# The tail of the second feed-forward layer: its last down chunk, the final normalisation and the output stores, with the weight slots of the last chunk in both layers

A Trainium2 kernel in Tile, reviewed for correctness before it was run.

## The reference

~~~python
import jax, jax.numpy as jnp
from jax import lax
import numpy as np
D_MODEL = 1024
BATCH = 1
SEQ = 512
DEPTH = 2
N_MIXERS = 2
N_MLA_LAYERS = (DEPTH + 1) // 2
N_SGU_LAYERS = DEPTH // 2
MLA_HEADS = 8
QK_NOPE_DIM = 128
QK_ROPE_DIM = 64
QK_HEAD_DIM = QK_NOPE_DIM + QK_ROPE_DIM
V_HEAD_DIM = 128
Q_LORA_RANK = 256
KV_LORA_RANK = 128
ROPE_THETA = 10000.0
Q_BLOCK = 128
SGU_CHUNK = 128
SGU_WIDTH = 2 * D_MODEL
SGU_GROUPS = 8
SGU_GROUP_DIM = SGU_WIDTH // SGU_GROUPS
FFN_HIDDEN = 4 * D_MODEL
NORM_EPS = 1e-6
LN_EPS = 1e-5
kernel_name = "hybrid_mla_chunked_sgu_trunk"
def rms_norm(x, g):
    xf = x.astype(jnp.float32)
    y = xf * lax.rsqrt(jnp.mean(xf * xf, axis=-1, keepdims=True) + NORM_EPS)
    return (y * g.astype(jnp.float32)).astype(x.dtype)
def layer_norm(x, g, b):
    xf = x.astype(jnp.float32)
    mu = jnp.mean(xf, axis=-1, keepdims=True)
    var = jnp.mean(jnp.square(xf - mu), axis=-1, keepdims=True)
    y = (xf - mu) * lax.rsqrt(var + LN_EPS)
    return (y * g.astype(jnp.float32) + b.astype(jnp.float32)).astype(x.dtype)
def apply_rope(x, cos, sin):
    x1, x2 = jnp.split(x.astype(jnp.float32), 2, axis=-1)
    out = jnp.concatenate([x1 * cos - x2 * sin, x2 * cos + x1 * sin], axis=-1)
    return out.astype(x.dtype)
def mla_mixer(h, positions, w_dkv, q_norm, kv_norm, w_uq, w_ukv, w_o):
    B, S, _ = h.shape
    lat = h @ w_dkv
    c_q, c_kv, k_rope = jnp.split(lat, [Q_LORA_RANK, Q_LORA_RANK + KV_LORA_RANK], axis=-1)
    c_q = rms_norm(c_q, q_norm)
    c_kv = rms_norm(c_kv, kv_norm)
    q = (c_q @ w_uq).reshape(B, S, MLA_HEADS, QK_HEAD_DIM)
    q_nope, q_rope = jnp.split(q, [QK_NOPE_DIM], axis=-1)
    kv = (c_kv @ w_ukv).reshape(B, S, MLA_HEADS, QK_NOPE_DIM + V_HEAD_DIM)
    k_nope, v = jnp.split(kv, [QK_NOPE_DIM], axis=-1)
    inv_freq = ROPE_THETA ** (-jnp.arange(0, QK_ROPE_DIM, 2, dtype=jnp.float32) / QK_ROPE_DIM)
    ang = positions.astype(jnp.float32)[..., None] * inv_freq
    cos, sin = jnp.cos(ang), jnp.sin(ang)
    q_rope = apply_rope(q_rope, cos[:, :, None, :], sin[:, :, None, :])
    k_rope = apply_rope(k_rope, cos, sin)
    nb = S // Q_BLOCK
    qn_b = q_nope.reshape(B, nb, Q_BLOCK, MLA_HEADS, QK_NOPE_DIM).transpose(1, 0, 2, 3, 4)
    qr_b = q_rope.reshape(B, nb, Q_BLOCK, MLA_HEADS, QK_ROPE_DIM).transpose(1, 0, 2, 3, 4)
    key_idx = jnp.arange(S)
    scale = QK_HEAD_DIM ** -0.5
    def attend(args):
        qn, qr, blk = args
        s = (jnp.einsum('bqhd,bkhd->bhqk', qn, k_nope)
             + jnp.einsum('bqhr,bkr->bhqk', qr, k_rope))
        s = s.astype(jnp.float32) * scale
        q_idx = blk * Q_BLOCK + jnp.arange(Q_BLOCK)
        causal = key_idx[None, :] <= q_idx[:, None]
        s = jnp.where(causal[None, None], s, -jnp.inf)
        p = jax.nn.softmax(s, axis=-1).astype(v.dtype)
        return jnp.einsum('bhqk,bkhd->bqhd', p, v)
    o = lax.map(attend, (qn_b, qr_b, jnp.arange(nb)))
    o = o.transpose(1, 0, 2, 3, 4).reshape(B, S, MLA_HEADS * V_HEAD_DIM)
    return o @ w_o
def chunked_sgu_mixer(h, w_in, ln_g, ln_b, w_spatial, b_spatial, w_out):
    B, S, _ = h.shape
    z = jax.nn.gelu(h @ w_in, approximate=False)
    u, v = jnp.split(z, 2, axis=-1)
    v = layer_norm(v, ln_g, ln_b)
    nc = S // SGU_CHUNK
    vg = v.reshape(B, nc, SGU_CHUNK, SGU_GROUPS, SGU_GROUP_DIM)
    w_causal = jnp.tril(w_spatial)
    mixed = (jnp.einsum('gts,bcsgd->bctgd', w_causal, vg)
             + b_spatial.T[None, None, :, :, None])
    v = mixed.reshape(B, S, SGU_WIDTH)
    return (u * v) @ w_out
def sq_relu_mlp(h, w_up, w_down):
    return jnp.square(jax.nn.relu(h @ w_up)) @ w_down
def setup_inputs(seed: int = 0) -> dict:
    key = jax.random.key(seed)
    ks = jax.random.split(key, 24)
    f32 = jnp.float32
    def nrm(k, shape, fan_in, gain=1.0):
        return jax.random.normal(k, shape, f32) * (gain * fan_in ** -0.5)
    def gain(k, shape):
        return 1.0 + 0.02 * jax.random.normal(k, shape, f32)
    x = jax.random.normal(ks[0], (BATCH, SEQ, D_MODEL), f32)
    offset = jax.random.randint(ks[1], (BATCH, 1), 0, 1024, dtype=jnp.int32)
    positions = offset + jnp.arange(SEQ, dtype=jnp.int32)[None, :]
    return {
        "x": x,
        "positions": positions,
        "norm_mix": gain(ks[2], (DEPTH, D_MODEL)),
        "norm_ffn": gain(ks[3], (DEPTH, D_MODEL)),
        "final_norm": gain(ks[4], (D_MODEL,)),
        "mla_w_dkv": nrm(ks[5], (N_MLA_LAYERS, D_MODEL, Q_LORA_RANK + KV_LORA_RANK + QK_ROPE_DIM), D_MODEL),
        "mla_q_norm": gain(ks[6], (N_MLA_LAYERS, Q_LORA_RANK)),
        "mla_kv_norm": gain(ks[7], (N_MLA_LAYERS, KV_LORA_RANK)),
        "mla_w_uq": nrm(ks[8], (N_MLA_LAYERS, Q_LORA_RANK, MLA_HEADS * QK_HEAD_DIM), Q_LORA_RANK),
        "mla_w_ukv": nrm(ks[9], (N_MLA_LAYERS, KV_LORA_RANK, MLA_HEADS * (QK_NOPE_DIM + V_HEAD_DIM)), KV_LORA_RANK),
        "mla_w_o": nrm(ks[10], (N_MLA_LAYERS, MLA_HEADS * V_HEAD_DIM, D_MODEL), MLA_HEADS * V_HEAD_DIM),
        "sgu_w_in": nrm(ks[11], (N_SGU_LAYERS, D_MODEL, 2 * SGU_WIDTH), D_MODEL),
        "sgu_ln_g": gain(ks[12], (N_SGU_LAYERS, SGU_WIDTH)),
        "sgu_ln_b": 0.02 * jax.random.normal(ks[13], (N_SGU_LAYERS, SGU_WIDTH), f32),
        "sgu_w_spatial": nrm(ks[14], (N_SGU_LAYERS, SGU_GROUPS, SGU_CHUNK, SGU_CHUNK), SGU_CHUNK, 0.5),
        "sgu_b_spatial": gain(ks[15], (N_SGU_LAYERS, SGU_GROUPS, SGU_CHUNK)),
        "sgu_w_out": nrm(ks[16], (N_SGU_LAYERS, SGU_WIDTH, D_MODEL), SGU_WIDTH),
        "ffn_w_up": nrm(ks[17], (DEPTH, D_MODEL, FFN_HIDDEN), D_MODEL),
        "ffn_w_down": nrm(ks[18], (DEPTH, FFN_HIDDEN, D_MODEL), FFN_HIDDEN),
    }
def reference(x, positions, norm_mix, norm_ffn, final_norm,
              mla_w_dkv, mla_q_norm, mla_kv_norm, mla_w_uq, mla_w_ukv, mla_w_o,
              sgu_w_in, sgu_ln_g, sgu_ln_b, sgu_w_spatial, sgu_b_spatial, sgu_w_out,
              ffn_w_up, ffn_w_down):
    for i in range(DEPTH):
        h = rms_norm(x, norm_mix[i])
        j = i // N_MIXERS
        if i % N_MIXERS == 0:
            x = x + mla_mixer(h, positions, mla_w_dkv[j], mla_q_norm[j], mla_kv_norm[j],
                              mla_w_uq[j], mla_w_ukv[j], mla_w_o[j])
        else:
            x = x + chunked_sgu_mixer(h, sgu_w_in[j], sgu_ln_g[j], sgu_ln_b[j],
                                      sgu_w_spatial[j], sgu_b_spatial[j], sgu_w_out[j])
        h = rms_norm(x, norm_ffn[i])
        x = x + sq_relu_mlp(h, ffn_w_up[i], ffn_w_down[i])
    return rms_norm(x, final_norm)
_first_inputs = setup_inputs
def setup_inputs(seed=0):
    import zlib
    import numpy as np
    out = dict(_first_inputs(seed))
    spreads = {}
    factors = {'norm_mix': 5.074,
     'final_norm': 8.456,
     'mla_q_norm': 8.0,
     'mla_kv_norm': 8.0,
     'sgu_ln_g': 64.0,
     'sgu_ln_b': 64.0,
     'sgu_b_spatial': 24.692,
     'norm_ffn': 8.0}
    for name, (base, spread) in spreads.items():
        noise = np.random.default_rng([zlib.crc32(name.encode()), seed]).standard_normal(out[name].shape)
        drawn = base * np.exp(spread * noise) if base else spread * noise
        out[name] = __import__('jax').numpy.asarray(drawn.astype(out[name].dtype))
    for name, factor in factors.items():
        out[name] = (out[name] * factor).astype(out[name].dtype)
    return out
_narrow_inputs = setup_inputs
def setup_inputs(seed=0):
    out = dict(_narrow_inputs(seed))
    wider = {'final_norm': 3.28, 'sgu_ln_g': 5.85, 'sgu_ln_b': 5.62, 'sgu_b_spatial': 5.1}
    for name, times in wider.items():
        mean = out[name].mean()
        out[name] = (mean + times * (out[name] - mean)).astype(out[name].dtype)
    return out
_drawn_inputs = setup_inputs
def setup_inputs(seed=0):
    import zlib
    import numpy as np
    out = dict(_drawn_inputs(seed))
    spreads = {}
    factors = {}
    for name, (base, spread) in spreads.items():
        noise = np.random.default_rng([zlib.crc32(name.encode()), seed]).standard_normal(out[name].shape)
        drawn = base * np.exp(spread * noise) if base else spread * noise
        out[name] = __import__('jax').numpy.asarray(drawn.astype(out[name].dtype))
    for name, factor in factors.items():
        out[name] = (out[name] * factor).astype(out[name].dtype)
    return out
~~~

## The kernel before

This version passed the check below.

Parts that the change does not touch are left out, as marked.

~~~python
import math
from contextlib import ExitStack, contextmanager
from fractions import Fraction
import concourse.bass as bass
import concourse.tile as tile
from concourse import mybir
from concourse._compat import with_exitstack
from concourse.masks import make_identity
F32 = mybir.dt.float32
F32R = mybir.dt.float32r
I32 = mybir.dt.int32
AF = mybir.ActivationFunctionType
ALU = mybir.AluOpType
PSUM = bass.MemoryType.PSUM
P = 128
T = 512
NT = T // P
D = 1024
KD = D // P
NH = 8
RQ = 256
RKV = 128
SGW = 2048
EPS = 1e-6
LN_EPS = 1e-5
SCALE = 192.0 ** -0.5
NEG = -1.0e30
WARM = 14
MAGIC = 1.5 * 2.0 ** 23
ORDERED = (
    mybir.EngineType.PE, mybir.EngineType.Activation, mybir.EngineType.DVE, mybir.EngineType.Pool,
)
VECS = (
# ... lines 34 to 46 left out
def trunk(ctx: ExitStack, tc: tile.TileContext, a):
    nc = tc.nc
    pers = ctx.enter_context(tc.tile_pool(name="pers", bufs=1))
    gxp = ctx.enter_context(tc.tile_pool(name="gxp", bufs=8))
    wp = ctx.enter_context(tc.tile_pool(name="wp", bufs=3))
    sp = ctx.enter_context(tc.tile_pool(name="sp", bufs=16))
    psp = ctx.enter_context(tc.tile_pool(name="psp", bufs=8, space=PSUM))
    count = [0]
    def nm(s):
        count[0] += 1
        return f"{s}_{count[0]}"
    fixed = [None]
    def psum():
        if fixed[0] is not None:
            return fixed[0]()
        return psp.tile([P, T], F32, tag="ps", name=nm("ps"))
    scratch = []
    @contextmanager
    def stage(n):
        with tc.tile_pool(name=nm("tp"), bufs=n) as p:
# ... lines 67 to 69 left out
    def raw_tile(shape, name="wr"):
        return wp.tile(list(shape), F32, tag="wr", name=nm(name), bufs=2)
    def tmp(shape=(P, T), tag="t", **kw):
        return scratch[-1].tile(list(shape), F32, tag=tag, name=nm(tag), **kw)
    def small(n=NT):
        return sp.tile([P, max(n, 2)], F32, tag=f"s{n}", name=nm("s"))[:, 0:n]
    def pair(pool, tag, bufs=None, n=T):
        kw = {} if bufs is None else {"bufs": bufs}
        h = pool.tile([P, n], F32R, tag=tag, name=nm("h"), **kw)
        l = pool.tile([P, n], F32R, tag=tag, name=nm("l"), **kw)
        return h, l
    def mm3(out, l, r, start, stop, terms=(0, 1, 2), **kw):
        (lh, ll), (rh, rl) = l, r
        for t in terms:
# ... lines 84 to 87 left out
    def gpair(t=None):
        if t is None:
            t = gxp.tile([P, 4, T // 2], F32R, tag="g", name=nm("g"))
        t = t.rearrange("p k n -> p (k n)")
        return t[:, 0:T], t[:, T : 2 * T]
    def low(eng, l, src, h):
        return eng.tensor_sub(l, src, h.bitcast(F32))
    def split(hl, src, eng=None):
        nc.scalar.copy(hl[0], src)
        low(eng or nc.vector, hl[1], src, hl[0])
# ... lines 98 to 112 left out
    def wtiles(n1, n2, shift=0):
        return tuple(
            wp.tile([P, 2112], F32R, tag=t, name=nm(t))[:, shift : shift + n1 * n2].rearrange(
# ... lines 116 to 119 left out
    def unit(src, n1, n2):
        raw = raw_tile((P, n1, n2), "wr")
        nc.sync.dma_start(raw, src)
        return split(wtiles(n1, n2), raw)
    def wview(w, r0, rows, c0, cols):
        return w[r0 : r0 + rows, c0 : c0 + cols].rearrange("(k p) c -> p k c", p=P)
    @contextmanager
    def in_order():
# ... lines 128 to 135 left out
        for i in traced[at:]:
            if i.engine in ORDERED:
                if i.engine in before:
                    tc.add_manual_dep(
# ... lines 140 to 151 left out
    ident = pers.tile([P, P], F32, name="ident")
    make_identity(nc, ident)
    ones = pers.tile([P, P], F32, name="ones")
    nc.vector.memset(ones, 1.0)
    ones_r = pers.tile([P, P], F32R, name="ones_r")
    nc.scalar.copy(ones_r, ones)
    G = pers.tile([P, P], F32, name="G")
# ... lines 159 to 162 left out
    x = pers.tile([P, NT, D], F32, name="x")
# ... lines 164 to 178 left out
    def diagonals(r):
# ... lines 180 to 184 left out
        return dg.rearrange("p i q -> p (i q)")
    def row_form(dg, parts=False):
        ps = psum()
        if not parts:
# ... lines 189 to 196 left out
    class Norm:
        def __init__(self, late):
            self.sums = sp.tile([P, NT, 2], F32, tag="ss", name=nm("ss"), bufs=8)
# ... lines 200 to 206 left out
        def square(self, i, u):
# ... lines 208 to 211 left out
            )
        def mean(self):
            for iu in self.left:
                self.square(*iu)
# ... lines 216 to 223 left out
    H = T // 2
    G6 = []
    def four(dtype=F32R):
        return gxp.tile([P, 4, H], dtype, tag="g", name=nm("g"))
# ... lines 228 to 232 left out
    class Quarters:
        def __init__(self, key, base, first=0):
            self.halves = (first, 1 - first)
            self.g = [gcol(key, base + k) for k in range(KD)]
        def row(self, k):
            return self.halves[k] * 512
        def turn(self, e, lo, hi):
            for k in range(4):
# ... lines 241 to 245 left out
                )
        def first(self):
            self.a11, self.a21, s3 = [four(F32) for _ in range(3)]
            self.turn(0, self.a11, self.a21)
            self.A11 = split((four(), four()), self.a11)
            nc.vector.tensor_sub(s3, self.a11, self.a21)
            self.S3 = split((four(), four()), s3)
        def rest(self, a12, a22, n1):
            self.turn(1, a12, a22)
            stt = nc.vector.scalar_tensor_tensor
# ... lines 256 to 270 left out
    NC = len(cuts) - 1
# ... lines 272 to 274 left out
    latents = lp.enter_context(tc.tile_pool(name="latents", bufs=1))
    cq = [pair(latents, "c", 6) for _ in range(2)]
    ckv = pair(latents, "c", 6)
    mask = latents.tile([P, T], F32, name="mask")
    sin, cos, ang, aab = (
        latents.tile([P, NT, 32], F32, name=t) for t in ("sin", "cos", "ang", "aab")
    )
    with tc.tile_pool(name="start", bufs=1) as stp:
        rows = stp.tile([nrow, P], F32, name="rows")
        nc.sync.dma_start(rows, a["vecs"])
        posi = stp.tile([NT, P], I32, name="posi")
        invf = stp.tile([P, 32], F32, name="invf")
        xsrc = a["x"].rearrange("b (i p) d -> p (b i) d", p=P)
        draw = []
        for c in range(NC):
# ... lines 290 to 292 left out
            t = stp.tile([P, n, 448], F32, name=f"draw{c}")
# ... lines 294 to 298 left out
        posf = stp.tile([NT, P], F32, name="posf")
        def angles():
            def stile(s):
                return stp.tile([P, NT, 32], F32, tag="ang", name=nm(s), bufs=6)
# ... lines 303 to 306 left out
            C = _two_pi_pieces()
# ... lines 308 to 329 left out
            ):
                part = stp.tile([P, NT, 32], F32, tag="part", name=nm("part"), bufs=13)
# ... lines 332 to 382 left out
        sums = stp.tile([P, NC, NT], F32, name="sums")
        def x_squares(c):
            n = cuts[c + 1] - cuts[c]
            for i in range(NT):
                junk = stp.tile([P, n * P], F32, tag=f"sq{n}", name=nm("sq"), bufs=2)
# ... lines 388 to 400 left out
        pos = stp.tile([P, NT], F32, name="pos")
# ... lines 402 to 455 left out
    with tc.tile_pool(name="att", bufs=1) as att:
        wuq = a["mla_w_uq"][0].rearrange("(k p) (h c) -> p k h c", p=P, h=NH)
        def uq_part(c0, c1):
            n = c1 - c0
            raw = raw_tile((P, 2, NH, n), "wq")
            for k in range(2):
                nc.sync.dma_start(raw[:, k], wuq[:, k, :, c0:c1])
            return split(wtiles(2, NH * n), raw.rearrange("p k h c -> p k (h c)"))
        def chained(sq, n, scale):
            st = tok_sums(sq)
            m = small()
# ... lines 467 to 470 left out
            r = inv_sqrt(m)
            def rest():
                r2 = small()
                nc.vector.scalar_tensor_tensor(
# ... lines 475 to 478 left out
        def rope(eng, src, n, cs, sn, dst, new=tmp):
            s4 = src.rearrange("p n (e f) -> p n e f", e=2)
            A, B = new((P, n, 2, 32)), new((P, n, 2, 32))
# ... lines 482 to 489 left out
        def stack():
            return att.tile([P, 4, 2, 64], F32R, tag="pt", name=nm("st"), bufs=10)
# ... lines 492 to 527 left out
        qr = [att.tile([P, T], F32R, tag="qo", name=nm("qr"), bufs=13) for _ in range(NH)]
# ... lines 529 to 566 left out
        def k_tile(shape=(P, NT, 64)):
            return att.tile(list(shape), F32, tag="kr", name=nm("kr"), bufs=4)
        def k_rope_tr():
            for v in range(2):
# ... lines 571 to 576 left out
                t = att.tile([P, T], F32R, name=f"krT{v}")
# ... lines 578 to 666 left out
        def scores(h):
# ... lines 668 to 675 left out
            for i in range(NT):
# ... lines 677 to 692 left out
                p = att.tile([P, n], F32, tag=f"p{i}", name=nm("p"), bufs=1)
# ... lines 694 to 718 left out
        O = {}
# ... lines 720 to 731 left out
        wo = a["mla_w_o"][0]
        def project(h0, u, after=None, cut=1):
            raw = raw_tile((P, 4, 512), "wr")
            nc.sync.dma_start(raw, wview(wo, h0 * P, 512, u * 512, 512))
# ... lines 736 to 740 left out
            def piece(i):
                ps = psum()
                isl = slice(i * P, (i + 1) * P)
                for k in range(4):
                    oh, ol = O[h0 + k]
                    mm3(ps, (oh[:, isl], ol[:, isl]), (wh[:, k, :], wl[:, k, :]), k == 0, k == 3)
                nc.vector.tensor_add(x[:, i, us], x[:, i, us], ps)
                if after is not None:
                    after(i, u)
            return (
                [lambda k=k: part(k) for k in range(0, 4, cut)],
                [lambda i=i: piece(i) for i in range(NT)],
            )
        norm = Norm(1)
        def after(i, u):
            norm.add(i, u)
        waiting = []
        def go(n):
            for _ in range(min(n, len(waiting))):
                waiting.pop(0)()
        splits = []
        def sgo(n):
            for _ in range(min(n, len(splits))):
                splits.pop(0)()
        def pgo(h):
            if h >= 4 and not splits:
                go(1)
        scores(0)
# ... lines 769 to 775 left out
        for h in range(NH):
            if h in (3, 5):
                parts, pieces = project(0, (h - 3) // 2, cut=2)
                splits += parts
                waiting += pieces
            probs_tr(h)
            first, second = (keys, query) if h in (1, 3) else (query, keys)
            if 1 <= h and h + 2 < NH:
                first(h + 2)
            if h + 1 < NH:
                scores(h + 1)
# ... lines 787 to 795 left out
        go(8)
        gx0 = Quarters("norm_ffn", 0)
        for u in range(2):
            parts, pieces = project(4, u, after, 4)
            if u == 1:
                pieces.insert(2, gx0.first)
            for f in parts + pieces:
                f()
    lp.close()
    g6 = ctx.enter_context(tc.tile_pool(name="g6", bufs=1))
    G6.extend(g6.tile([P, 4, H], F32R, name=f"g6_{k}") for k in range(6))
    class Slots:
        def __init__(self, tiles):
            self.free = list(tiles)
        def get(self):
            return self.free.pop(0)
        def get_but(self, others):
            k = next((k for k, t in enumerate(self.free) if not any(t is o for o in others)), 0)
            return self.free.pop(k)
        def put(self, t):
            self.free.append(t)
    def load(t, src):
        nc.sync.dma_start(t, src)
    def add(t, src):
        nc.gpsimd.dma_start(t, src, accum_op=ALU.add)
    def ffn(layer, xq, norm, pool, after=None, last=None, mid=None):
        w_up, w_dn = a["ffn_w_up"][layer], a["ffn_w_down"][layer]
        r2, nr2 = small(), small()
        shared = [raw_tile((P, 4, 512)) for _ in range(2)]
        raws = Slots(
            shared + [pool.tile([P, 4, 512], F32, name=nm("wb")) for _ in range(4)]
        )
        squares = Slots([pool.tile([P, 4, H], F32, name=nm("sq")) for _ in range(7)])
        banks = [psum() for _ in range(8)]
        spare = []
        def next_spare():
            spare.append(spare.pop(0))
            return spare[-1]
        fixed[0] = next_spare
        spare += banks[4:8]
        def up(c):
            def w(i, k):
                return wview(w_up, xq.row(k), 512, c * 1024 + i * 512, 512)
            s, sq, acc = {}, {}, {}
            X, YZ = banks[0:2], banks[2:4]
            acc = {"X": X, "Y": YZ, "Z": YZ if c else banks[4:6]}
            def fetch(name, i, k):
                s[name] = raws.get()
                load(s[name], w(i, k))
            def w11():
                fetch("b", 0, 0)
                return "b"
            def w12():
                fetch("c", 0, 1)
                return "c"
            def p1():
                fetch("a", 1, 0)
                add(s["a"], w(1, 1))
                return "a"
# ... lines 855 to 863 left out
            def w22():
                fetch("c", 1, 1)
                return "c"
            def both(name, f):
                if name not in sq:
                    sq[name] = squares.get()
                for j in range(2):
# ... lines 871 to 875 left out
            def plus(name, sums):
                both(name, lambda t, j: nc.vector.tensor_add(t, t, pv(acc[sums][j])))
            def square(name, scale):
                t = sq[name]
                nc.scalar.activation(t, t, AF.Relu, scale=scale)
                nc.scalar.activation(t, t, AF.Square)
            def end1():
                keep("a11", "X")
            def end2():
                plus("a11", "Z")
                square("a11", 1.0)
            def end5():
                keep("a22", "Y")
            def end6():
                keep("a21", "X")
            def end7():
                plus("a22", "X")
                square("a22", -1.0)
            def end3():
                plus("a21", "Y")
                square("a21", 1.0)
            def end4():
                both("a12", lambda t, j: nc.scalar.activation(
                    t, pv(acc["X"][j]), AF.Relu, scale=-1.0))
                nc.scalar.activation(sq["a12"], sq["a12"], AF.Square)
            def item(weights, right, sums, first, end, free=False):
                ww = []
                def prepare():
                    name = weights()
                    ww.extend(split(wtiles(4, 512, 16), s[name]))
                    if free:
                        raws.put(s.pop(name))
                def go():
                    r = getattr(xq, right)
                    for m in range(4):
                        ms = slice(m * P, (m + 1) * P)
                        out = acc[sums][m // 2][:, (m % 2) * H : (m % 2 + 1) * H]
                        for k in range(4):
                            mm3(
                                out, (ww[0][:, k, ms], ww[1][:, k, ms]),
                                (r[0][:, k, :], r[1][:, k, :]),
                                first and k == 0 and m % 2 == 0, k == 3, skip_group_check=True,
                            )
                    end()
# ... lines 920 to 927 left out
            if c == 0:
                begin = m1[1]
                def first():
                    begin()
                    three = [squares.get() for _ in range(3)]
                    xq.rest(*three)
                    for t in three:
                        squares.put(t)
                    nc.vector.reciprocal(r2, norm.mean())
                    nc.vector.tensor_scalar(
                        out=nr2, in0=r2, scalar1=-1.0, scalar2=None, op0=ALU.mult
                    )
                return [(m1[0], first), m5, m2, m6, m7, m3, m4], sq
            return [m1, m2, m5, m6, m7, m3, m4], sq
        def accumulate(i, u, ps, r):
# ... lines 943 to 946 left out
        def down(c, sq):
            alone = c == 3
            def w(k, u):
                return wview(w_dn, c * 1024 + k * 512, 512, u * 512, 512)
            s = {}
            acc = {"X": banks[4:6], "Y": banks[6:8], "Z": banks[2:4] if alone else banks[6:8]}
            def fetch(name, k, u):
                s[name] = raws.get_but(shared if alone else ())
                load(s[name], w(k, u))
            def w11():
                fetch("f" if alone else "a", 0, 0)
                if alone:
                    fetch("a", 0, 1)
                    add(s["a"], w(0, 0))
                return "f" if alone else "a"
            def w21():
                fetch("c", 1, 0)
                return "c"
            def p1():
                if not alone:
                    add(s["a"], w(0, 1))
                return "a"
            def w22():
                fetch("b", 1, 1)
                return "b"
            def p2():
                return "a"
            def p3():
                add(s["b"], w(0, 1))
                return "b"
            def p4():
                add(s["a"], w(1, 0))
                return "a"
            def n1():
                sq["n1"] = squares.get()
                nc.vector.tensor_sub(sq["n1"], sq["a22"], sq["a21"])
                nc.vector.tensor_sub(sq["a21"], sq["a11"], sq["a21"])
                return "n1"
            def s4():
                for t, src in (("a11", "n1"), ("a12", "a12")):
                    nc.vector.scalar_tensor_tensor(
                        out=sq[t], in0=sq[src], scalar=-1.0, in1=sq["a11"],
                        op0=ALU.mult, op1=ALU.subtract,
                    )
                squares.put(sq.pop("n1"))
                return "a12"
            def item(
                left, weights, sums, first, then, free=False, free_left=False, late=None, mid=None,
            ):
                w = []
                def prepare():
                    name = weights()
                    q = left()
                    w.append(split(
                        tuple(
                            pool.tile([P, 4, H], F32R, tag="q", name=nm("q"), bufs=4)
# ... lines 1003 to 1005 left out
                    if free_left:
                        squares.put(sq.pop(q))
                    w.append(split(wtiles(4, 512), s[name]))
                    if free:
                        raws.put(s.pop(name))
                    if late is not None:
                        late()
                def go():
                    l, r = w
                    for b in range(2):
                        bs = slice(b * P, (b + 1) * P)
                        for k in range(4):
                            mm3(
                                acc[sums][b], (l[0][:, k, bs], l[1][:, k, bs]),
                                (r[0][:, k, :], r[1][:, k, :]),
                                first and k == 0, k == 3, skip_group_check=True,
                            )
                        if b == 0 and mid is not None:
                            mid()
                    it, u, r, done = then
                    for b in range(2):
                        i = it * 2 + b
                        accumulate(i, u, acc[sums][b], r)
                        if done and c == 3 and after is not None:
                            after(i, u)
                return prepare, go
            def t2():
                nc.vector.tensor_add(s["a"], s["a"], s["b"])
            return [
                item(lambda: "a11", w11, "X", True, (0, 0, r2, False), alone),
                item(lambda: "a12", w21, "Z", True, (0, 0, r2, True), True),
                item(n1, p1, "Y", True, (1, 1, nr2, False)),
                item(s4, w22, "Y", False, (0, 1, nr2, False), False, True, t2),
                item(lambda: "a11", p2, "X", False, (0, 1, nr2, True), False, True),
                item(lambda: "a21", p3, "X", False, (1, 1, nr2, True), True, True),
                item(
                    lambda: "a22", p4, "X", False, (1, 0, r2, True), True, True,
                    mid=mid if alone else None,
                ),
            ]
        work, sq = up(0)
        for c in range(1, 4):
            ups, new = up(c)
            for p, q in zip(ups, down(c - 1, sq)):
                work += [p, q]
            sq = new
        n_mixed = len(work)
        if last is None:
            work += down(3, sq)
        ahead = 2
        for prepare, _ in work[:ahead]:
            prepare()
        for j, (_, go) in enumerate(work):
            if j == 1:
                spare[:] = banks[6:8]
            if j == 7:
                spare[:] = []
            if j == n_mixed:
                spare[:] = banks[0:2]
            go()
            if j + ahead < len(work):
                work[j + ahead][0]()
        if last is not None:
            spare[:] = banks
            last(
                r2,
                [
                    split(
                        (four(), four()) if n < 2 else tuple(
                            pool.tile([P, 4, H], F32R, tag="q", name=nm("q"), bufs=4)
                            for _ in range(2)
                        ), sq[t],
                    )
                    for n, t in enumerate(("a11", "a12", "a21", "a22"))
                ],
            )
        fixed[0] = None
    norm1 = Norm(0)
    gx1 = Quarters("norm_mix", KD, 1)
    with stage(1), tc.tile_pool(name="ffn0", bufs=1) as fp:
        ffn(0, gx0, norm, fp, norm1.add, None, gx1.first)
    norm2 = Norm(0)
    gx2 = Quarters("norm_ffn", KD, 1)
    with stage(1), tc.tile_pool(name="sgu", bufs=1) as sg:
        w_in, w_out = a["sgu_w_in"][0], a["sgu_w_out"][0]
        wt = sg.tile([P, 8, P], F32, name="wt")
        Bt = sg.tile([P, 16, P], F32, name="Bt")
        v = [sg.tile([P, NT, 1024], F32, name=nm("v")) for _ in range(2)]
        stats = sg.tile([P, P], F32, name="stats")
        st = stats[:, 0:96].rearrange("p (i c e) -> p i c e", i=NT, c=4)
        mv = stats[:, 96:104].rearrange("p (i e) -> p i e", e=2)
        names = ("a11", "a12", "a21", "a22")
        u0 = sg.tile([P, NT, 1024], F32, name="u0")
        uq = [
            {t: o[:, n, :].rearrange("p (k n) -> p k n", k=4) for n, t in enumerate(names)}
            for o in (u0, v[0])
        ]
        def halves_of(t):
            return [
                t[:, 2 * n : 2 * n + 2, :].rearrange("p a (b c) -> p (a b) c", b=2)
                for n in range(2)
            ]
        R1, R2 = (raw_tile((P, 4, 512)) for _ in range(2))
        W = sg.tile([P, 4, 512], F32, name=nm("wb"))
        U1, U2 = halves_of(u0)
        V1, V2 = halves_of(v[1])
        BT = Bt.rearrange("p (k a) t -> p k (a t)", k=4)
        banks = [psum() for _ in range(8)]
        B, A, C, E = (banks[2 * n : 2 * n + 2] for n in range(4))
        spare = E + C
        def next_spare():
            spare.append(spare.pop(0))
            return spare[-1]
        fixed[0] = next_spare
        def staged(c):
# ... lines 1121 to 1124 left out
        def mix_load():
            for gg in range(2):
                nc.gpsimd.dma_start(wsp[:, gg], ws_src[:, gg * 4 : gg * 4 + 4, :])
                nc.gpsimd.dma_start(
                    v[1][:, 2 + gg, 0:512], bs_src[gg * 512 : (gg + 1) * 512].partition_broadcast(P)
                )
                nc.gpsimd.affine_select(
                    out=wsp[:, gg], in_=wsp[:, gg], compare_op=ALU.is_ge, fill=0.0, base=0,
                    pattern=[[0, 4], [-1, P]], channel_multiplier=1,
# ... lines 1134 to 1136 left out
        def mix_transposed(gg):
            ps = psum()
            for g4 in range(4):
                nc.tensor.transpose(ps[:, g4 * P : (g4 + 1) * P], wsp[:, gg, g4, :], ident)
            nc.scalar.copy(wt_half(gg), ps)
        def mix_shifts(gg):
            ps = psum()
            nc.tensor.matmul(ps, lhsT=ones, rhs=wt_half(gg), start=True, stop=True)
            for g4 in range(4):
# ... lines 1146 to 1156 left out
        def weights(w, name, make, shift=0):
            make()
            w.extend(split(wtiles(4, 512, shift), s[name]))
        def rows_item(acc, first, left, name, make, end, late=None):
            w, l = [], []
            def prepare():
                l.extend(left())
                weights(w, name, make)
                if late is not None:
# ... lines 1166 to 1175 left out
            return prepare, go
        def cols_item(acc, first, right, name, make, end):
            w = []
            def go():
# ... lines 1180 to 1191 left out
        def gate(c, X, Y, slots):
# ... lines 1193 to 1231 left out
            def p2():
                nc.vector.tensor_add(s[na], s[na], s[nb])
            def item(acc, first, left, *args):
                return rows_item(acc, first, lambda: getattr(gx1, left), *args)
            return [
# ... lines 1237 to 1322 left out
        def outer(X, Y, Z):
# ... lines 1324 to 1350 left out
            slots = {"a0": W, "a1": BT, "c0": R1, "c1": R2, "b0": V1, "b1": V2}
            def product(acc, first, left, name, make, end, extra=None, late=None):
                for h in range(2):
                    def lefts(h=h):
# ... lines 1355 to 1362 left out
                    ))
            def put(n, k, u):
                return lambda h: get(f"{n}{h}", slots[f"{n}{h}"], w(k, h, u))
            def sum_(n, k, u):
# ... lines 1367 to 1374 left out
            product(X, False, "a21", "b", sum_("b", 0, 1), lambda: accumulate(X, 1, 1, -1, True))
            product(X, False, "a22", "a", sum_("a", 1, 0), lambda: accumulate(X, 1, 0, 1, True))
            return items
        work = [
            i for two in zip(gate(0, A, E, (R1, U1, W)), gate(1, B, C, (R2, U2, W))) for i in two
        ]
        work += other(0, A, E, C, (R1, W, R2, W)) + other(1, C, E, A, (R2, R1, W, R1))
        work += outer(A, C, E)
        then = {}
        def after(n, f):
            then.setdefault(n, []).append(f)
        def begin():
            gx1.rest(*(uq[0][t] for t in ("a11", "a12", "a21")))
            r = inv_sqrt(norm1.mean())
            with tc.issue_after(root[0].ins):
                mix_load()
            norms["r"], norms["nr"] = r, small()
            nc.vector.tensor_scalar(
                out=norms["nr"], in0=r, scalar1=-1.0, scalar2=None, op0=ALU.mult
# ... lines 1394 to 1396 left out
        def deviations():
            for i in range(NT):
                nc.vector.bn_aggr(out=mv[:, i, :], in_=st[:, i])
            var = small()
            nc.vector.tensor_scalar(
                out=var, in0=mv[:, :, 1], scalar1=LN_EPS, scalar2=None, op0=ALU.add
            )
            norms["rstd"] = inv_sqrt(var)
            norms["shift"] = small()
            nc.vector.scalar_tensor_tensor(
                out=norms["shift"], in0=mv[:, :, 0], scalar=-1.0, in1=norms["rstd"],
                op0=ALU.mult, op1=ALU.mult,
            )
        def normalised(c):
            for i in range(NT):
                nc.scalar.activation(
                    v[c][:, i, :], v[c][:, i, :], AF.Identity, scale=norms["rstd"][:, i : i + 1],
                    bias=norms["shift"][:, i : i + 1],
                )
        def banks_are(t):
            spare[:] = t
        after(0, begin)
        after(6, lambda: banks_are(E))
        after(8, rows_of_r)
        after(9, lambda: (mix_transposed(0), mix_transposed(1)))
        after(10, lambda: (mix_shifts(0), mix_shifts(1)))
        after(13, deviations)
        after(13, lambda: banks_are(B))
        after(15, lambda: normalised(0))
        for n in range(4):
            after(16 + n, lambda n=n: (mixed_tile(2 * n), mixed_tile(2 * n + 1)))
        after(18, lambda: gated(0, "a11"))
        after(19, lambda: normalised(1))
        after(19, lambda: gated(0, "a22"))
        after(20, lambda: gated(0, "a21"))
        after(20, lambda: gated(0, "a12"))
        for n in range(4):
            after(21 + n, lambda n=n: (mixed_tile(8 + 2 * n), mixed_tile(9 + 2 * n)))
        after(24, lambda: gated(1, "a11"))
        after(25, lambda: gated(1, "a22"))
        after(26, lambda: gated(1, "a21"))
        after(27, lambda: gated(1, "a12"))
        after(40, gx2.first)
        assert len(work) == 42
        ahead = 2
        for prepare, _ in work[:ahead]:
            prepare()
        for j, (_, go) in enumerate(work):
            go()
            for f in then.get(j, ()):
                f()
            if j + ahead < len(work):
                work[j + ahead][0]()
        fixed[0] = None
    with stage(1), tc.tile_pool(name="ffn1", bufs=1) as fp:
        out = a["out"].rearrange("b (i p) d -> p (b i) d", p=P)
        def last_products(r2, quarters):
            w_dn = a["ffn_w_down"][1]
            ws = {}
            gb = four(F32).rearrange("p k n -> p (k n)")
            for u in range(2):
                for kh in range(2):
                    raw = raw_tile((P, 4, 512))
                    nc.sync.dma_start(raw, wview(w_dn, 3 * 1024 + kh * 512, 512, u * 512, 512))
                    if u + kh < 2:
                        wh, wl = split(wtiles(4, 512), raw)
                        parts = [(wh[:, k, :], wl[:, k, :]) for k in range(4)]
                    else:
                        parts = [split(gpair(G6[k]), raw[:, k, :]) for k in range(4)]
                    for k in range(4):
                        ws[u, kh * 4 + k] = parts[k]
            nc.sync.dma_start(gb, a["final_norm"].partition_broadcast(P))
            ssum = fp.tile([P, 16, 4], F32, name="ssum")
            def block(i, c0, cols, e):
                ps = psum()[:, 0:cols]
                bs = slice(i % 2 * P, (i % 2 + 1) * P)
                u, w0 = c0 // 512, c0 % 512
                for k in range(8):
                    h, l = quarters[i // 2 * 2 + k // 4]
                    mm3(
                        ps, (h[:, k % 4, bs], l[:, k % 4, bs]),
                        tuple(t[:, w0 : w0 + cols] for t in ws[u, k]), k == 0, k == 7,
                    )
                yy = x[:, i, c0 : c0 + cols]
                nc.vector.scalar_tensor_tensor(
                    out=yy, in0=ps, scalar=r2[:, i : i + 1], in1=yy, op0=ALU.mult, op1=ALU.add
                )
                junk = tmp()
                nc.scalar.activation(
                    junk[:, 0:cols], yy, AF.Square, accum_out=ssum[:, i, e : e + 1]
                )
            def mean(i, e, rest):
                m = small(1)
                nc.vector.tensor_scalar(
                    out=m, in0=ssum[:, i, e : e + 1], scalar1=1.0 / D, scalar2=rest,
                    op0=ALU.mult, op1=ALU.add,
                )
                return m
            def inverse(m):
                r = small(1)
                nc.gpsimd.tensor_tensor(out=r, in0=m, in1=mhalf[:, 0:1], op=ALU.pow)
                return r
            def finish(i):
                r = inverse(mean(i, 1, mean(i, 0, EPS)))
                nc.vector.scalar_tensor_tensor(
                    out=x[:, i, :], in0=x[:, i, :], scalar=r, in1=gb, op0=ALU.mult, op1=ALU.mult,
                )
                nc.sync.dma_start(out[:, i, :], x[:, i, :])
            for i in range(0, 2):
                block(i, 0, 512, 0)
            for i in range(0, 2):
                block(i, 512, 512, 1)
                finish(i)
            block(2, 0, 512, 0)
            block(2, 512, 512, 1)
            finish(2)
            i = NT - 1
            z = gpair(four(F32))
            m = EPS
            for e, (c0, cols) in enumerate(((0, 512), (512, 256), (768, 256))):
                block(i, c0, cols, e)
                m = mean(i, e, m)
                nc.vector.tensor_mul(
                    z[c0 // 512][:, c0 % 512 : c0 % 512 + cols], x[:, i, c0 : c0 + cols],
                    gb[:, c0 : c0 + cols],
                )
            r = inverse(m)
            nc.vector.tensor_scalar(out=z[1], in0=z[1], scalar1=r, scalar2=None, op0=ALU.mult)
            nc.scalar.activation(z[0], z[0], AF.Copy, scale=r)
            for uo in (1, 0):
                nc.sync.dma_start(out[:, i, uo * 512 : (uo + 1) * 512], z[uo])
        ffn(1, gx2, norm2, fp, None, last_products)
_INS = [
    "x", "positions", "final_norm", "mla_w_dkv", "mla_w_uq", "mla_w_ukv", "mla_w_o", "sgu_w_in",
    "sgu_w_spatial", "sgu_b_spatial", "sgu_w_out", "ffn_w_up", "ffn_w_down",
]
def kernel(**inputs):
    import numpy as np
    import concourse.bacc as bacc
    from concourse.bass_utils import run_bass_kernel_spmd
    nc = bacc.Bacc("TRN2", target_bir_lowering=False, num_devices=1, dynamic_dma_scratch_size=4096)
    arrays = {n: np.ascontiguousarray(inputs[n]) for n in _INS}
    arrays["vecs"] = np.concatenate([np.asarray(inputs[n]).reshape(-1, P) for n, _ in VECS])
    arrays["inv_freq"] = (10000.0 ** (-np.arange(0, 64, 2) / 64)).astype(np.float32)
    aps = {}
    for n, v in arrays.items():
        aps[n] = nc.dram_tensor(f"in_{n}", v.shape, mybir.dt.from_np(v.dtype), kind="ExternalInput").ap()
    aps["out"] = nc.dram_tensor("out_0", (1, T, D), F32, kind="ExternalOutput").ap()
    with tile.TileContext(nc) as tc:
        trunk(tc, aps)
# ... lines 1547 to 1549 left out
~~~

## The change

The last down chunk of the second feed-forward layer used to be a plain eight-product matmul in `last_products`. It now goes through the same seven-product `down(3, sq)` as the first layer. The final RMS norm becomes a per-tile callback, `normalised(i, u)`, which runs as each half row of `x` is finished and stores rows as they complete. In the last chunk `p3` also loads its weight sum into a fresh slot, so that it need not wait for `t2` to finish with the old one.

~~~diff
--- before.py
+++ after.py
@@ -817,9 +817,9 @@
     def load(t, src):
         nc.sync.dma_start(t, src)
     def add(t, src):
         nc.gpsimd.dma_start(t, src, accum_op=ALU.add)
-    def ffn(layer, xq, norm, pool, after=None, last=None, mid=None):
+    def ffn(layer, xq, norm, pool, after=None, mid=None):
         w_up, w_dn = a["ffn_w_up"][layer], a["ffn_w_down"][layer]
         r2, nr2 = small(), small()
         shared = [raw_tile((P, 4, 512)) for _ in range(2)]
         raws = Slots(
@@ -971,10 +971,13 @@
                 return "b"
             def p2():
                 return "a"
             def p3():
-                add(s["b"], w(0, 1))
-                return "b"
+                if alone:
+                    fetch("g", 1, 1)
+                name = "g" if alone else "b"
+                add(s[name], w(0, 1))
+                return name
             def p4():
                 add(s["a"], w(1, 0))
                 return "a"
             def n1():
@@ -1030,8 +1033,10 @@
                             after(i, u)
                 return prepare, go
             def t2():
                 nc.vector.tensor_add(s["a"], s["a"], s["b"])
+                if alone:
+                    raws.put(s.pop("b"))
             return [
                 item(lambda: "a11", w11, "X", True, (0, 0, r2, False), alone),
                 item(lambda: "a12", w21, "Z", True, (0, 0, r2, True), True),
                 item(n1, p1, "Y", True, (1, 1, nr2, False)),
@@ -1049,10 +1054,9 @@
             for p, q in zip(ups, down(c - 1, sq)):
                 work += [p, q]
             sq = new
         n_mixed = len(work)
-        if last is None:
-            work += down(3, sq)
+        work += down(3, sq)
         ahead = 2
         for prepare, _ in work[:ahead]:
             prepare()
         for j, (_, go) in enumerate(work):
@@ -1064,27 +1068,13 @@
                 spare[:] = banks[0:2]
             go()
             if j + ahead < len(work):
                 work[j + ahead][0]()
-        if last is not None:
-            spare[:] = banks
-            last(
-                r2,
-                [
-                    split(
-                        (four(), four()) if n < 2 else tuple(
-                            pool.tile([P, 4, H], F32R, tag="q", name=nm("q"), bufs=4)
-                            for _ in range(2)
-                        ), sq[t],
-                    )
-                    for n, t in enumerate(("a11", "a12", "a21", "a22"))
-                ],
-            )
         fixed[0] = None
     norm1 = Norm(0)
     gx1 = Quarters("norm_mix", KD, 1)
     with stage(1), tc.tile_pool(name="ffn0", bufs=1) as fp:
-        ffn(0, gx0, norm, fp, norm1.add, None, gx1.first)
+        ffn(0, gx0, norm, fp, norm1.add, gx1.first)
     norm2 = Norm(0)
     gx2 = Quarters("norm_ffn", KD, 1)
     with stage(1), tc.tile_pool(name="sgu", bufs=1) as sg:
         w_in, w_out = a["sgu_w_in"][0], a["sgu_w_out"][0]
@@ -1449,84 +1439,47 @@
                 work[j + ahead][0]()
         fixed[0] = None
     with stage(1), tc.tile_pool(name="ffn1", bufs=1) as fp:
         out = a["out"].rearrange("b (i p) d -> p (b i) d", p=P)
-        def last_products(r2, quarters):
-            w_dn = a["ffn_w_down"][1]
-            ws = {}
-            gb = four(F32).rearrange("p k n -> p (k n)")
-            for u in range(2):
-                for kh in range(2):
-                    raw = raw_tile((P, 4, 512))
-                    nc.sync.dma_start(raw, wview(w_dn, 3 * 1024 + kh * 512, 512, u * 512, 512))
-                    if u + kh < 2:
-                        wh, wl = split(wtiles(4, 512), raw)
-                        parts = [(wh[:, k, :], wl[:, k, :]) for k in range(4)]
-                    else:
-                        parts = [split(gpair(G6[k]), raw[:, k, :]) for k in range(4)]
-                    for k in range(4):
-                        ws[u, kh * 4 + k] = parts[k]
-            nc.sync.dma_start(gb, a["final_norm"].partition_broadcast(P))
-            ssum = fp.tile([P, 16, 4], F32, name="ssum")
-            def block(i, c0, cols, e):
-                ps = psum()[:, 0:cols]
-                bs = slice(i % 2 * P, (i % 2 + 1) * P)
-                u, w0 = c0 // 512, c0 % 512
-                for k in range(8):
-                    h, l = quarters[i // 2 * 2 + k // 4]
-                    mm3(
-                        ps, (h[:, k % 4, bs], l[:, k % 4, bs]),
-                        tuple(t[:, w0 : w0 + cols] for t in ws[u, k]), k == 0, k == 7,
-                    )
-                yy = x[:, i, c0 : c0 + cols]
+        gb = []
+        ssum = fp.tile([P, 16, 4], F32, name="ssum")
+        def normalised(i, u):
+            if not gb:
+                gb.extend(four(F32).rearrange("p k n -> p (k n)") for _ in range(2))
+                nc.sync.dma_start(gb[0], a["final_norm"].partition_broadcast(P))
+            us = slice(u * 512, (u + 1) * 512)
+            junk = tmp()
+            nc.scalar.activation(junk, x[:, i, us], AF.Square, accum_out=ssum[:, i, u : u + 1])
+            z = gb[1][:, us] if i == NT - 1 else None
+            if (i, u) == (NT - 1, 1):
+                nc.vector.tensor_mul(z, x[:, i, us], gb[0][:, us])
+            first = 0 if i < 2 else 1
+            m = small(1)
+            nc.vector.tensor_scalar(
+                out=m, in0=ssum[:, i, u : u + 1], scalar1=1.0 / D,
+                scalar2=EPS if u == first else half[i], op0=ALU.mult, op1=ALU.add,
+            )
+            half[i] = m
+            if u == first:
+                return
+            r = small(1)
+            nc.gpsimd.tensor_tensor(out=r, in0=m, in1=mhalf[:, 0:1], op=ALU.pow)
+            if z is None:
                 nc.vector.scalar_tensor_tensor(
-                    out=yy, in0=ps, scalar=r2[:, i : i + 1], in1=yy, op0=ALU.mult, op1=ALU.add
-                )
-                junk = tmp()
-                nc.scalar.activation(
-                    junk[:, 0:cols], yy, AF.Square, accum_out=ssum[:, i, e : e + 1]
-                )
-            def mean(i, e, rest):
-                m = small(1)
-                nc.vector.tensor_scalar(
-                    out=m, in0=ssum[:, i, e : e + 1], scalar1=1.0 / D, scalar2=rest,
-                    op0=ALU.mult, op1=ALU.add,
-                )
-                return m
-            def inverse(m):
-                r = small(1)
-                nc.gpsimd.tensor_tensor(out=r, in0=m, in1=mhalf[:, 0:1], op=ALU.pow)
-                return r
-            def finish(i):
-                r = inverse(mean(i, 1, mean(i, 0, EPS)))
-                nc.vector.scalar_tensor_tensor(
-                    out=x[:, i, :], in0=x[:, i, :], scalar=r, in1=gb, op0=ALU.mult, op1=ALU.mult,
+                    out=x[:, i, :], in0=x[:, i, :], scalar=r, in1=gb[0], op0=ALU.mult, op1=ALU.mult,
                 )
                 nc.sync.dma_start(out[:, i, :], x[:, i, :])
-            for i in range(0, 2):
-                block(i, 0, 512, 0)
-            for i in range(0, 2):
-                block(i, 512, 512, 1)
-                finish(i)
-            block(2, 0, 512, 0)
-            block(2, 512, 512, 1)
-            finish(2)
-            i = NT - 1
-            z = gpair(four(F32))
-            m = EPS
-            for e, (c0, cols) in enumerate(((0, 512), (512, 256), (768, 256))):
-                block(i, c0, cols, e)
-                m = mean(i, e, m)
-                nc.vector.tensor_mul(
-                    z[c0 // 512][:, c0 % 512 : c0 % 512 + cols], x[:, i, c0 : c0 + cols],
-                    gb[:, c0 : c0 + cols],
-                )
-            r = inverse(m)
-            nc.vector.tensor_scalar(out=z[1], in0=z[1], scalar1=r, scalar2=None, op0=ALU.mult)
-            nc.scalar.activation(z[0], z[0], AF.Copy, scale=r)
+                return
+            nc.scalar.activation(gb[1][:, 512:], gb[1][:, 512:], AF.Copy, scale=r)
+            nc.vector.scalar_tensor_tensor(
+                out=z, in0=x[:, i, us], scalar=r, in1=gb[0][:, us], op0=ALU.mult, op1=ALU.mult,
+            )
             for uo in (1, 0):
-                nc.sync.dma_start(out[:, i, uo * 512 : (uo + 1) * 512], z[uo])
-        ffn(1, gx2, norm2, fp, None, last_products)
+                nc.sync.dma_start(
+                    out[:, i, uo * 512 : (uo + 1) * 512], gb[1][:, uo * 512 : (uo + 1) * 512]
+                )
+        half = {}
+        ffn(1, gx2, norm2, fp, normalised)
 _INS = [
     "x", "positions", "final_norm", "mla_w_dkv", "mla_w_uq", "mla_w_ukv", "mla_w_o", "sgu_w_in",
     "sgu_w_spatial", "sgu_b_spatial", "sgu_w_out", "ffn_w_up", "ffn_w_down",
 ]
~~~

## The check

The check is the build for the chip, then a run in the instruction-level simulator with its race detector on. The run must end, and the outputs must be finite and agree with the reference within bounds. The ways it can end:

A. it passes
B. a data race: two accesses to the same memory (SBUF, PSUM or DRAM) that nothing orders, a PSUM bank conflict among them
C. a semaphore race: a wait that different increments can meet, or an increment or clear that is not ordered with a wait and can change what the wait sees
D. deadlock or hang: instructions wait on each other for ever, whether the build finds the cycle, the simulator stops, or the run times out
E. NaN or inf turns up in an output or on the way
F. wrong values: finite, but they differ from the reference by more than the check allows
G. a read of memory that was never written or still holds another tile's data, or an access out of bounds
H. the build refuses the kernel: no space, an operand or instruction that the hardware rules do not allow, or a check of the builder such as low-precision accumulation
I. the chip stops the program with an error

## The review, before the run

**Algebra of the last chunk.** Write the weight blocks as B11=w(0,0), B12=w(0,1), B21=w(1,0), B22=w(1,1).
- The operands are `n1` = a22−a21, new a21 = a11−a21, new a11 = a21−a22−a11, and new a12 = a11−a12−a21+a22 (original values on the right).
- Item 6 needs B12+B22. `fetch("g", 1, 1)` followed by `add(s[name], w(0, 1))` gives exactly that, the same sum as the old `b`.
- X after item 6 is a21·B11 − a22·(B11+B12+B22). Item 7 adds a22·(B11+B12+B21+B22), which leaves a21·B11+a22·B21.
- Quarters (0,1) and (1,1) also reduce to the plain products once the `nr2` signs are applied.

**Weight slots.** `raws` has six tiles, two of them shared.
- In chunk 3, `f` and `a` are taken, then `f` is put back after its split. `c` is taken and put, then `b` is taken.
- `t2` runs as `late`, after the split of `b`. It reads `b` and only then does `raws.put(s.pop("b"))`.
- No later item asks for `s["b"]`, because `p3` returns `"g"`, and `free` puts `g` back. At most two slots are held at a time, so `get_but(shared)` always finds a pool tile.
- The reused tile is the same tile object. The load therefore waits for the earlier split or `t2`, the accumulating DMA waits for the load, and the split waits for the accumulate. For c<3 the old path is kept.

**Callback order.** Items marked done call `after` in the order (0,0), (1,0), (0,1), (1,1), (2,1), (3,1), (2,0), (3,0).
- `first = 0 if i < 2 else 1` matches this, so `half[i]` exists before its second use and EPS enters once.
- Each row is scaled only after both of its halves are final, since down(3) is the last contribution.
- For row 3, u=1 writes `gb[1][:, 512:]` with x·g, and u=0 later scales it by `r`. `z` for u=0 is written in one step. Both stores read initialised columns.

**g slots.** `gb` takes two of the eight `g` tiles. Their old holders are the quarters of `gx2`, last read by the matmuls of up(3), which come before every item of down(3). The first layer takes seven such tiles through `mid` later in the same chunk, in item 7. No cycle was found.

**Small tiles.** `small(1)` is called 8 times for `m` and 4 times for `r`, against 16 buffers. `junk` has one buffer and only ScalarE writes it. `ssum` gets a distinct column for each (i, u).

**PSUM.** The callback takes no bank. Z of the last chunk is `banks[2:4]`, whose earlier readers are the ends of up(3). Tile orders the restart after them. The first layer already uses this layout.

**Python scope.** `normalised` rebinds a name from the SGU section, but those lambdas have already run. `half` is bound before `ffn(1, ...)` is called. Both `ffn` calls match the shortened signature, with `gx1.first` now sixth as `mid`.

**Operand rules.** The same kinds of instruction were used before: `AF.Copy` with a pointer scale, `pow` on GpSimd over SBUF operands, and `tensor_scalar` with an immediate and a pointer. GpSimd touches no PSUM. The accumulating DMAs stay on GpSimd, where the Trainium skill's DMA page requires them.

**Space.** The pool keeps the same tags as before, and `ssum` was already in it. Fewer `g` tiles are needed at the tail.

**Numerics.** One more chunk of the second layer now goes through sums and differences of blocks. Three of its four chunks and all four of the first layer already did so with the same three-term split. The extra rounding should be small.

The place that deserves the least trust is this added cancellation just before the final norm. Next is the release of `b` inside `t2`, which the slot trace closes.

Chances: A 0.91, B 0.01, C 0.005, D 0.025, E 0.005, F 0.025, G 0.005, H 0.01, I 0.005.

Forecast: A

## The result

The version passed the check. It also gave the right result on a Trainium2 chip.

## Why

The version passed the check and gave the right result on a chip. No variant with a part left out was run, so what follows rests on the code.

**The products.** Write B11 to B22 for `w(0, 0)`, `w(0, 1)`, `w(1, 0)`, `w(1, 1)`, and S = B11+B12+B22.
- `w11` builds B11+B12 in `a`, and `t2` turns it into S.
- `p3` must supply B12+B22. `fetch("g", 1, 1)` with `add(s[name], w(0, 1))` gives that.
- After item 6, X is a21·B11 − a22·S. `p4` adds B21 to `a`, so item 7 leaves a21·B11 + a22·B21.
- The other three quarters also reduce to the plain products once the `nr2` signs are applied.
- Fetching `g` from `w(0, 1)` and then adding `w(0, 1)` again would have given finite wrong values (not run).

**The slot of `b`.** `prepare` splits `s[name]`, releases the slot if `free`, and only then calls `late()`.
- Item 4 passes `False` for `free`. So `t2` still finds `s["b"]`, reads it, and then runs `raws.put(s.pop("b"))`.
- With `free` set there, `t2` would have met a missing key while the program was traced.
- Had the old `p3` been kept, which adds into `s["b"]` without a fetch, the key would have been missing in item 6.
- `g` gets the tile that `f` held, the same tile object, so Tile's access history orders the new load behind the split of `f`. It also orders the accumulating DMA behind the load.

**X across the reads.** `accumulate` reads X after item 1, and item 5 goes on adding to it with `first` false. The Trainium skill's PSUM page allows a synchronised read in the middle of a group, but a second start in the same bank and quadrant clears the bits of the open group.
- In this chunk X is `banks[4:6]`, Y is `banks[6:8]` and Z is `banks[2:4]`, so after item 1 no start falls in X's banks.
- `spare` is `banks[0:2]`, and `normalised` takes no bank at all.
- If Z shared X's banks, item 2 would overwrite X's partial sum with its own product, and item 5 would add to that product instead (not run).

**When rows are final.** The callback is gated by `done and c == 3`. The items marked done are (0,0), (0,1), (1,1), (1,0) in (tile pair, column half).
- Rows 0 and 1 therefore finish u=0 first, and rows 2 and 3 finish u=1 first.
- `first = 0 if i < 2 else 1` matches that order. EPS enters once, and `half[i]` exists when it is read.
- With `first = 0` for all rows, the call (2,1) would have looked up a missing `half[2]`.
- A row of `x` is scaled in place only in its second call, after both halves have been squared.

**The last row.** Call (3,1) writes `gb[1][:, 512:]` as x·g. Call (3,0) multiplies it by `r` and writes the other half in full. Both stores follow those writes.

**The `g` tiles.** `gb` is first taken in item 2 of `down(3)`. The matmuls that read the quarters of `gx2` come earlier in the list, so the wait points backward and no cycle forms.

**Not settled.** The outputs are within bounds, but the size of the extra rounding from the added sums and differences is not shown. The bodies of `accumulate` and part of `up` are left out. The effect on run time is not shown.

## On a chip

A simulator pass by itself leaves open how DMA timing falls out on silicon. The skill's DMA page says an accumulating DMA can lose a write that lands between its read and its own write, so each `add` needs the earlier load's semaphore. Here the chip run gave the right result, so nothing of this kind showed.

## The review in hindsight

The forecast was A, and A is the result. Two steps decided it. The algebra line "Item 6 needs B12+B22" closed the risk of wrong values from the renamed slot. The list "(0,0), (1,0), (0,1), (1,1), (2,1), (3,1), (2,0), (3,0)" closed the risk of scaling a row too early.

One step claims a little more than it shows. "At most two slots are held at a time, so `get_but(shared)` always finds a pool tile" counts only the slots of `down(3)`. It takes for granted that `up(3)` and `down(2)` have returned theirs. The returns of `down(2)` can be read in its item list. Those of `up` are partly in left-out lines, and the first layer, which already ran this chunk, supports them.

Of the starts in this chunk, the PSUM paragraph named Z's alone. It did not say why X survives item 2's start, which is that the two use different banks.

The weakest place named, the cancellation before the final norm, stayed within the check's bounds.

## What to carry to other kernels

When a multi-product block scheme gains a new buffer for one sum, expand every output block by hand with the buffer contents at that step. Follow the order of split, release and late hook inside the prepare function. When a per-tile callback replaces a final pass, list the calls in order and check that each row is complete before it is scaled, and that any "first half" test matches that order. For a PSUM sum that is read and then continued, check that no other group starts in its bank and quadrant in between.
